# A change to a kernel

A Trainium2 kernel in Tile. Each change is traced through the code before it is run; then its result is given, and at the end why.

## The inputs

From the reference program:

~~~python
D_MODEL = 1024
BATCH = 1
SEQ = 1024
DEPTH = 1
GRID_W = 64
CTX_LEN = 256
D_BRANCH = D_MODEL // 2
NA_HEAD_DIM = 64
NA_HEADS = D_BRANCH // NA_HEAD_DIM
WIN_ROWS = 8
WIN_COLS = 16
Q_COLS = 16
BAND_COLS = min(Q_COLS + WIN_COLS, GRID_W)
SHORT_CONV_W = 3
CONF_CONV_W = 31
N_BRANCH = 3
EPS = 1e-6
NEG_INF = -1e30
A_Q = 0 * D_BRANCH
A_K = 1 * D_BRANCH
A_V = 2 * D_BRANCH
A_Z = 3 * D_BRANCH
B_B = 4 * D_BRANCH
B_C = 5 * D_BRANCH
B_V = 6 * D_BRANCH
B_Z = 7 * D_BRANCH
C_GLU = 8 * D_BRANCH
C_Z = 10 * D_BRANCH
GATES = 11 * D_BRANCH
D_IN = GATES + N_BRANCH * D_MODEL
kernel_name = 'hybrid_na_shortconv_conformer_dit'
_drawn_inputs = setup_inputs
def setup_inputs(seed: int = 0) -> dict:
    key = jax.random.key(seed)
    ks = jax.random.split(key, 20)
    def nrm(k, shape, scale):
        return jax.random.normal(k, shape, jnp.float32) * scale
    return {
        'x': nrm(ks[0], (BATCH, SEQ, D_MODEL), 1.0),
        'c': nrm(ks[1], (BATCH, D_MODEL), 1.0),
        'ctx': nrm(ks[2], (BATCH, CTX_LEN, D_MODEL), 1.0),
        'c_ctx': nrm(ks[3], (D_MODEL,), 1.0),
        'norm_g': 1.0 + nrm(ks[4], (DEPTH, D_MODEL), 0.05),
        'w_ada': nrm(ks[5], (DEPTH, D_MODEL, 3 * D_MODEL), D_MODEL ** -0.5),
        'b_ada': nrm(ks[6], (DEPTH, 3 * D_MODEL), 0.02),
        'w_in': nrm(ks[7], (DEPTH, D_MODEL, D_IN), D_MODEL ** -0.5),
        'q_norm_g': 1.0 + nrm(ks[8], (DEPTH, NA_HEAD_DIM), 0.05),
        'k_norm_g': 1.0 + nrm(ks[9], (DEPTH, NA_HEAD_DIM), 0.05),
        'rpb': nrm(ks[10], (DEPTH, NA_HEADS, 2 * WIN_ROWS - 1, 2 * WIN_COLS - 1), 0.1),
        'conv_short_w': nrm(ks[11], (DEPTH, SHORT_CONV_W, D_BRANCH), SHORT_CONV_W ** -0.5),
        'conv_conf_w': nrm(ks[12], (DEPTH, CONF_CONV_W, D_BRANCH), CONF_CONV_W ** -0.5),
        'conv_conf_b': nrm(ks[13], (DEPTH, D_BRANCH), 0.02),
        'ln_conf_g': 1.0 + nrm(ks[14], (DEPTH, D_BRANCH), 0.05),
        'ln_conf_b': nrm(ks[15], (DEPTH, D_BRANCH), 0.02),
        'w_out_a': nrm(ks[16], (DEPTH, D_BRANCH, D_MODEL), D_BRANCH ** -0.5),
        'w_out_b': nrm(ks[17], (DEPTH, D_BRANCH, D_MODEL), D_BRANCH ** -0.5),
        'w_out_c': nrm(ks[18], (DEPTH, D_BRANCH, D_MODEL), D_BRANCH ** -0.5),
        'w_o': nrm(ks[19], (DEPTH, D_MODEL, D_MODEL), D_MODEL ** -0.5),
    }
def setup_inputs(seed=0):
    import zlib
    import numpy as np
    out = dict(_drawn_inputs(seed))
    spreads = {}
    factors = {'ctx': 3.369,
     'q_norm_g': 8.0,
     'k_norm_g': 8.0,
     'rpb': 49.503,
     'conv_conf_b': 8.0,
     'ln_conf_g': 7.172,
     'ln_conf_b': 27.228}
    for name, (base, spread) in spreads.items():
        noise = np.random.default_rng([zlib.crc32(name.encode()), seed]).standard_normal(out[name].shape)
        drawn = base * np.exp(spread * noise) if base else spread * noise
        out[name] = __import__('jax').numpy.asarray(drawn.astype(out[name].dtype))
    for name, factor in factors.items():
        out[name] = (out[name] * factor).astype(out[name].dtype)
    return out
~~~

## The kernel

This version passes the check below.

~~~python
from contextlib import ExitStack
import concourse.bass as bass
import concourse.tile as tile
from concourse import mybir
from concourse._compat import with_exitstack
from concourse.masks import make_identity
F32 = mybir.dt.float32
F32R = mybir.dt.float32r
BF16 = mybir.dt.bfloat16
AF = mybir.ActivationFunctionType
ALU = mybir.AluOpType
AX = mybir.AxisListType
PSUM = bass.MemoryType.PSUM
DRAM = bass.MemoryType.DRAM
P = 128
D = 1024
KT = 8
S = 1024
L = 256
EPS = 1e-6
HD = 64
IMG_W = 48
TYPE_OFF = (0, 288, 672)
MASK_N = 960
@with_exitstack
def tile_hybrid(ctx: ExitStack, tc, x, xT, cx, cond, crow, ng, w_ada, w_gate, b_ada, wqkv, wz,
                wout, wo, qg, kg, rpbs, mask, cs, cf, cfb, lng, lnb, out, dbg=None):
    nc = tc.nc
    pe, act, dve, pool = nc.tensor, nc.scalar, nc.vector, nc.gpsimd
    cst = ctx.enter_context(tc.tile_pool(name="cst", bufs=1))
    hp_pool = ctx.enter_context(tc.tile_pool(name="hT", bufs=1))
    wp = ctx.enter_context(tc.tile_pool(name="w", bufs=9))
    dram = ctx.enter_context(tc.tile_pool(name="dram", bufs=1, space=DRAM))
    mctx = ExitStack()
    ps_m = mctx.enter_context(tc.tile_pool(name="ps_m", bufs=3, space=PSUM))
    ident = cst.tile([P, P], F32, name="ident")
    make_identity(nc, ident)
    half_neg = cst.tile([P, 8], F32, name="half_neg")
    pool.memset(half_neg, -0.5)
    def const(src, shape, name):
        t = cst.tile(shape, F32, name=name)
        nc.sync.dma_start(t, src)
        return t
    cond_t = const(cond, [P, KT, 2], "cond_t")
    ng_t = const(ng, [P, KT], "ng_t")
    b_t = const(b_ada, [P, 24], "b_t")
    qg_t = const(qg, [P, 1], "qg_t")
    kg_t = const(kg, [P, 1], "kg_t")
    def rsqrt_mean(dst, ss, n, k):
        pool.tensor_scalar(out=dst, in0=ss, scalar1=1.0 / n, scalar2=EPS, op0=ALU.mult, op1=ALU.add)
        pool.tensor_tensor(out=dst, in0=dst, in1=half_neg[:, :k], op=ALU.pow)
    def split_chunk(src, n, lo_eng):
        raw = wp.tile([P, 384], F32, tag="wr", name="wr", bufs=3)
        nc.sync.dma_start(raw[:, :n], src)
        hi = wp.tile([P, 384], F32R, tag="wh", name="wh")
        act.copy(hi[:, :n], raw[:, :n])
        lo = wp.tile([P, 384], F32R, tag="wl", name="wl")
        lo_eng.tensor_tensor(out=lo[:, :n], in0=raw[:, :n], in1=hi[:, :n].bitcast(F32), op=ALU.subtract)
        return hi, lo
    def load_w(src, kts, lo_eng):
        parts = []
        for k0 in range(0, kts, 3):
            n = min(3, kts - k0)
            hi, lo = split_chunk(src[:, k0 * P : (k0 + n) * P], n * P, lo_eng)
            for i in range(n):
                parts.append((hi[:, i * P : (i + 1) * P], lo[:, i * P : (i + 1) * P]))
        return parts
    def mm3(ps, terms):
        n = len(terms)
        for i, (ah, al, bh, bl) in enumerate(terms):
            pe.matmul(ps, ah, bh, start=i == 0, stop=False)
            pe.matmul(ps, ah, bl, start=False, stop=False)
            pe.matmul(ps, al, bh, start=False, stop=i == n - 1)
    def qkv_weights(hp):
        return [split_chunk(wqkv[hp, :, k * 384 : (k + 1) * 384], 384, (dve, pool)[k % 2]) for k in range(KT)]
    vd = [dram.tile([S, P], F32, name=f"vd{i}") for i in range(4)]
    yad = [dram.tile([P, S], F32, name=f"yad{i}") for i in range(4)]
    ud = [dram.tile([P, S], F32, name=f"ud{i}") for i in range(4)]
    zad = [dram.tile([P, S], F32, name=f"zad{i}") for i in range(4)]
    ZA, BG, CG, BV, BZ, CA, CGL, CZ, GT = 0, 4, 8, 12, 16, 20, 24, 28, 32
    B512 = [slice(0, 512), slice(512, 1024)]
    state = {}
    qg8 = cst.tile([P, 1], F32, name="qg8")
    dve.tensor_scalar(out=qg8, in0=qg_t, scalar1=HD ** -0.5, scalar2=None, op0=ALU.mult)
    kgn = cst.tile([P, 1], F32, name="kgn")
    dve.tensor_scalar(out=kgn, in0=kg_t, scalar1=-1.0, scalar2=None, op0=ALU.mult)
    def qkv(hp, w=None):
        w = w or qkv_weights(hp)
        qT = a1.tile([P, S], F32, tag="qT", name="qT")
        kT = a1.tile([P, 8, P], F32, tag="kT", name="kT")
        kcT = a1.tile([P, L], F32, tag="kcT", name="kcT")
        tms = []
        for t in range(8):
            ps = ps_m.tile([P, 512], F32, tag="m", name="ps")
            sl = slice(t * P, (t + 1) * P)
            mm3(ps[:, :384], [(hh[k][:, sl], hl[k][:, sl], w[k][0], w[k][1]) for k in range(KT)])
            tm = a1.tile([P, 256], F32, tag="tm", name="tm", bufs=6)
            norm(ps[:, :256], tm, 4)
            vt = a1.tile([P, P], F32, tag="vt", name="vt", bufs=2)
            act.copy(vt, ps[:, 256:384])
            nc.scalar.dma_start(vd[hp][sl, :], vt)
            tms.append(tm)
            if t % 4 == 3:
                hf = t // 4
                ps = ps_m.tile([P, 512], F32, tag="m", name="psq")
                v = ps.rearrange("p (b r c) -> p r b c", b=4, r=8, c=16)
                for i in range(4):
                    pe.transpose(out=v[:, 2 * i : 2 * i + 2], in_=tms[i][:, :P], identity=ident)
                act.activation(qT[:, hf * 512 : hf * 512 + 512], ps, AF.Identity, scale=qg8)
                ps = ps_m.tile([P, 512], F32, tag="m", name="psk")
                v = ps.rearrange("p (j r c) -> p r j c", j=8, r=8, c=8)
                for i in range(4):
                    pe.transpose(out=v[:, 2 * i : 2 * i + 2], in_=tms[i][:, P:], identity=ident)
                act.activation(kT[:, :, hf * HD : hf * HD + HD], ps.rearrange("p (j n) -> p j n", j=8), AF.Identity, scale=kgn)
                tms = []
        vb = a1.tile([P, 8, P], F32, tag="vb", name="vb")
        vsrc = vd[hp].rearrange("(r j c) d -> j r c d", r=16, j=8, c=8)
        for j in range(8):
            nc.sync.dma_start(vb[:, j, :], vsrc[j])
        vc = [a1.tile([P, 2, P], F32R, tag=f"vc{h}", name="vc") for h in range(2)]
        psc = [ps_m.tile([P, 512], F32, tag="m", name="psc") for t in range(2)]
        for k in range(KT):
            if k % 2 == 0:
                cht = a1.tile([P, 2, 2 * L], F32R, tag="cht", name="cht", bufs=2)
                nc.sync.dma_start(cht.bitcast(F32), chd[k : k + 2].rearrange("k p n -> p k n"))
            wh, wl = w[k][0][:, 128:384], w[k][1][:, 128:384]
            for t in range(2):
                o = psc[t][:, :256]
                a, b = cht[:, k % 2, t * P : t * P + P], cht[:, k % 2, L + t * P : L + t * P + P]
                pe.matmul(o, a, wh, start=k == 0, stop=False)
                pe.matmul(o, a, wl, start=False, stop=False)
                pe.matmul(o, b, wh, start=False, stop=k == KT - 1)
        pst_ = ps_m.tile([P, 512], F32, tag="m", name="pskc")
        for t in range(2):
            tm = a1.tile([P, 256], F32, tag="tm", name="tmc", bufs=6)
            norm(psc[t][:, :P], tm[:, :P], 2)
            pe.transpose(out=pst_[:, t * P : (t + 1) * P], in_=tm[:, :P], identity=ident)
            act.copy(tm[:, P:], psc[t][:, P:256])
            for h in range(2):
                hs = slice(h * HD, h * HD + HD)
                hi, lo = vc[h][:, t, hs], vc[h][:, t, HD - h * HD : P - h * HD]
                src = tm[:, P + h * HD : P + h * HD + HD]
                act.copy(hi, src)
                pool.tensor_tensor(out=lo, in0=src, in1=hi.bitcast(F32), op=ALU.subtract)
        act.activation(kcT, pst_[:, :L], AF.Identity, scale=kgn)
        state[hp] = (qT, kT, kcT, vb, vc)
    def norm(ps, dst, n):
        sq = a1.tile([P, 256], F32, tag="sqh", name="sqh", bufs=1)
        act.activation(sq[:, : n * HD], ps, AF.Square)
        ss = a1.tile([P, 4], F32, tag="ssh", name="ssh", bufs=3)
        dve.tensor_reduce(out=ss[:, :n], in_=sq[:, : n * HD].rearrange("p (h d) -> p h d", d=HD), axis=AX.X, op=ALU.add)
        rsqrt_mean(ss[:, :n], ss[:, :n], HD, n)
        dve.tensor_tensor(out=dst.rearrange("p (h d) -> p h d", d=HD), in0=ps.rearrange("p (h d) -> p h d", d=HD),
                          in1=ss[:, :n].rearrange("p (h o) -> p h o", o=1).broadcast_to([P, n, HD]), op=ALU.mult)
    hh = [hp_pool.tile([P, S], F32R, name=f"hh{k}") for k in range(KT)]
    hl = [hp_pool.tile([P, S], F32R, name=f"hl{k}") for k in range(KT)]
    rp = ctx.enter_context(tc.tile_pool(name="rp", bufs=6, side="right"))
    chd = dram.tile([KT, P, 2 * L], F32, name="chd")
    def tmp(name="tmp"):
        return rp.tile([P, 512], F32, tag="tmp", name=name)
    a1ctx = ExitStack()
    a1 = a1ctx.enter_context(tc.tile_pool(name="a1", bufs=1))
    A_t = cst.tile([P, KT, 2], F32, name="A_t")
    B_t = cst.tile([P, KT, 2], F32, name="B_t")
    with tc.tile_pool(name="st", bufs=1) as st, tc.tile_pool(name="ps_t", bufs=1, space=PSUM) as pst:
        sig = st.tile([P, KT, 2], F32, name="sig")
        sc_t = st.tile([P, KT, 2], F32, name="sc_t")
        s4 = st.tile([P, KT, 4], F32, name="s4")
        s4r = st.tile([P, KT, 4], F32R, name="s4r")
        act.activation(sig, cond_t, AF.Sigmoid)
        pool.memset(s4, 0.0)
        dve.tensor_tensor(out=sc_t, in0=cond_t, in1=sig, op=ALU.mult)
        dve.tensor_copy(s4[:, :, 0::2], sc_t)
        dve.tensor_copy(s4r[:, :, 0::2], sc_t)
        dve.tensor_tensor(out=s4r[:, :, 1::2], in0=sc_t, in1=s4r[:, :, 0::2].bitcast(F32), op=ALU.subtract)
        def ada(col0):
            pr = [pst.tile([4, 512], F32, tag=f"ada{b}", name=f"ada{b}") for b in range(2)]
            for k in range(KT):
                w = st.tile([P, D], F32, tag="wada", name="wada", bufs=6)
                nc.sync.dma_start(w, w_ada[k, :, col0 : col0 + D])
                if k % 8 == 7:
                    for b in range(2):
                        pe.matmul(pr[b], s4[:, k, :], w[:, b * 512 : (b + 1) * 512], start=False, stop=True)
                else:
                    for b in range(2):
                        sl = slice(b * 512, (b + 1) * 512)
                        wh = st.tile([P, 512], F32R, tag="wadah", name="wadah", bufs=2)
                        act.copy(wh, w[:, sl])
                        wl = st.tile([P, 512], F32R, tag="wadal", name="wadal", bufs=2)
                        dve.tensor_tensor(out=wl, in0=w[:, sl], in1=wh.bitcast(F32), op=ALU.subtract)
                        pe.matmul(pr[b], s4r[:, k, :], wh, start=k == 0, stop=False)
                        pe.matmul(pr[b], s4r[:, k, :], wl, start=False, stop=False)
            row = [tmp("row")[:4] for b in range(2)]
            act.copy(row[0], pr[0])
            dve.tensor_copy(row[1], pr[1])
            pt = pst.tile([P, KT, 4], F32, tag="adat", name="adat")
            for k in range(KT):
                pe.transpose(out=pt[:, k, :], in_=row[k // 4][:, k % 4 * P : k % 4 * P + P], identity=ident[:4, :4])
            return pt
        def bcast2(t):
            return t.rearrange("p (k o) -> p k o", o=1).broadcast_to([P, KT, 2])
        def load_rows(src, t):
            xt = st.tile([P, D], F32, tag="xt", name="xt", bufs=5)
            nc.sync.dma_start(xt, src[t * P : (t + 1) * P, :])
            return xt
        def normed(xt):
            sq = st.tile([P, D], BF16, tag="sq", name="sq")
            ss = st.tile([P, 1], F32, tag="ss", name="ss", bufs=2)
            act.activation(sq, xt, AF.Square, accum_out=ss)
            rs = st.tile([P, 1], F32, tag="rs", name="rs", bufs=2)
            rsqrt_mean(rs, ss, D, 1)
            dve.tensor_scalar(out=xt, in0=xt, scalar1=rs, scalar2=None, op0=ALU.mult)
            return xt
        def modulated(tiles, i, his, los, t0):
            n = len(tiles) * P
            xs = []
            for k in range(KT):
                pt = pst.tile([P, 512], F32, tag="xT", name="xT_ps", bufs=2)
                for j, xt in enumerate(tiles):
                    pe.transpose(out=pt[:, j * P : (j + 1) * P], in_=xt[:, k * P : (k + 1) * P], identity=ident)
                xh = st.tile([P, 512], F32, tag="xh", name="xh", bufs=9)
                if k % 2:
                    act.activation(xh[:, :n], pt[:, :n], AF.Identity, scale=A_t[:, k, i : i + 1])
                else:
                    dve.tensor_scalar(out=xh[:, :n], in0=pt[:, :n], scalar1=A_t[:, k, i : i + 1], scalar2=None, op0=ALU.mult)
                xs.append(xh)
            step = P if t0 == 0 and i == 0 else n
            for a, b in ((0, step), (step, n)):
                if a == b:
                    continue
                for k in range(KT):
                    sl = slice(t0 * P + a, t0 * P + b)
                    if his is None:
                        cht = st.tile([P, 2 * L], F32R, tag="chs", name="chs", bufs=3)
                        hi, lo = cht[:, :L], cht[:, L:]
                    else:
                        hi, lo = his[k][:, sl], los[k][:, sl]
                    act.activation(hi, xs[k][:, a:b], AF.Identity, bias=B_t[:, k, i : i + 1])
                    dve.scalar_tensor_tensor(out=lo, in0=xs[k][:, a:b], scalar=B_t[:, k, i : i + 1],
                                             in1=hi.bitcast(F32), op0=ALU.add, op1=ALU.subtract)
                    if his is None:
                        nc.sync.dma_start(chd[k], cht.bitcast(F32))
        x0 = [load_rows(x, t) for t in range(4)]
        for xt in x0:
            normed(xt)
        pa = ada(D)
        t1 = st.tile([P, KT, 2], F32, name="t1")
        dve.tensor_tensor(out=t1, in0=pa[:, :, 0::2], in1=bcast2(b_t[:, 8:16]), op=ALU.add)
        dve.tensor_tensor(out=t1, in0=pa[:, :, 1::2], in1=t1, op=ALU.add)
        dve.scalar_tensor_tensor(out=A_t, in0=t1, scalar=1.0, in1=bcast2(ng_t), op0=ALU.add, op1=ALU.mult)
        pb = ada(0)
        dve.tensor_tensor(out=B_t, in0=pb[:, :, 0::2], in1=bcast2(b_t[:, 0:8]), op=ALU.add)
        dve.tensor_tensor(out=B_t, in0=pb[:, :, 1::2], in1=B_t, op=ALU.add)
        modulated(x0, 0, hh, hl, 0)
        w0 = qkv_weights(0)
        x1 = [normed(load_rows(x, t)) for t in range(4, 8)]
        modulated(x1, 0, hh, hl, 4)
        xc = [normed(load_rows(cx, t)) for t in range(2)]
        modulated(xc, 1, None, None, 0)
        qkv(0, w0)
    with tc.tile_pool(name="at", bufs=1, reuse_waits="tile") as at, \
            tc.tile_pool(name="ps_s", bufs=1, space=PSUM) as ps_s, \
            tc.tile_pool(name="ps_p", bufs=2, space=PSUM) as ps_p:
        mk = []
        for hf in range(2):
            m = at.tile([P, MASK_N], BF16, name=f"mk{hf}")
            for i in range(3):
                o, n = TYPE_OFF[i], (288, 384, 288)[i]
                mt_ = at.tile([P, 384], F32, tag="bias", name="mt_", bufs=3)
                nc.sync.dma_start(mt_[:, :n], mask[hf, :, o : o + n])
                act.copy(m[:, o : o + n], mt_[:, :n])
            mk.append(m)
        pbuf = []
        for i in range(4):
            t = at.tile([P, 768], F32, name=f"pbuf{i}")
            pad = t[:, :512].rearrange("p (j m) -> p j m", j=4)
            pool.memset(pad[:, :, 96:] if i % 2 == 0 else pad[:, :, :32], 0.0)
            pbuf.append(t)
        def stacks(hp, h):
            qT, kT, kcT, vb, vc = state[hp]
            hs = slice(h * HD, h * HD + HD)
            os = slice(HD - h * HD, P - h * HD)
            qd = at.tile([P, S], F32R, tag=f"qd{h}", name="qd")
            ql = at.tile([P, S], F32R, tag=f"ql{h}", name="ql")
            ks = at.tile([P, 8, P], F32R, tag=f"ks{h}", name="ks")
            kc = at.tile([P, L], F32R, tag=f"kc{h}", name="kc")
            vs = at.tile([P, 8, P], F32R, tag=f"vs{h}", name="vs")
            dve.tensor_copy(qd[hs], qT[hs])
            dve.tensor_copy(qd[os], qT[hs])
            dve.tensor_tensor(out=ql[hs], in0=qT[hs], in1=qd[hs].bitcast(F32), op=ALU.subtract)
            act.copy(kc[hs], kcT[hs])
            dve.tensor_tensor(out=kc[os], in0=kcT[hs], in1=kc[hs].bitcast(F32), op=ALU.subtract)
            act.copy(ks[hs], kT[hs])
            dve.tensor_tensor(out=ks[os], in0=kT[hs], in1=ks[hs].bitcast(F32), op=ALU.subtract)
            act.copy(vs[:, :, hs], vb[:, :, hs])
            pool.tensor_tensor(out=vs[:, :, os], in0=vb[:, :, hs], in1=vs[:, :, hs].bitcast(F32), op=ALU.subtract)
            return qd, ql, ks, kc, vs, vc[h]
        def attend(hp):
            ya = at.tile([P, 16, 64], F32, tag="ya", name="ya", bufs=1)
            for h in range(2):
                head = 2 * hp + h
                qd, ql, ks, kc, vs, vc = stacks(hp, h)
                hs = slice(h * HD, h * HD + HD)
                os = slice(HD - h * HD, P - h * HD)
                vt = []
                for hf in range(2):
                    v = at.tile([P, 12, IMG_W], F32, tag="vimg", name="vimg", bufs=3)
                    nc.sync.dma_start(v, rpbs[head, :, 4 - 4 * hf : 16 - 4 * hf])
                    vt.append(v)
                for cb in range(4):
                    j0, j1 = max(0, 2 * cb - 1), min(8, 2 * cb + 3)
                    n = j1 - j0
                    ty = (0, 1, 1, 2)[cb]
                    jj = j0 - (2 * cb - 1)
                    pts = []
                    for hf in range(2):
                        bias = at.tile([P, 384], F32, tag="bias", name="bias", bufs=3)
                        bv = bias[:, : n * 96].rearrange("p (j r c) -> p j r c", j=n, r=12)
                        iv = vt[hf][:, :, jj * 8 : (jj + n) * 8].rearrange("p r (j c) -> p j r c", j=n)
                        mv = mk[hf][:, TYPE_OFF[ty] : TYPE_OFF[ty] + n * 96].rearrange("p (j r c) -> p j r c", j=n, r=12)
                        pool.tensor_tensor(out=bv, in0=mv, in1=iv, op=ALU.subtract)
                        sl = ps_s.tile([P, 512], F32, tag="sl", name="sl")
                        sc = ps_s.tile([P, 512], F32, tag="sc", name="sc")
                        qs = slice(hf * 512 + cb * P, hf * 512 + cb * P + P)
                        rs = slice(hf * 32, hf * 32 + 96)
                        slv = sl[:, : n * 96].rearrange("p (j m) -> p j m", j=n)
                        pe.matmul(sc[:, :L], qd[:, qs], kc, start=True, stop=False)
                        pe.matmul(sc[:, :L], ql[hs, qs], kc[hs], start=False, stop=True)
                        pe.matmul(slv, qd[:, qs], ks[:, j0:j1, rs], start=True, stop=False)
                        pe.matmul(slv, ql[hs, qs], ks[hs, j0:j1, rs], start=False, stop=True)
                        mn = at.tile([P, 4], F32, tag="mn", name="mn", bufs=4)
                        dve.tensor_reduce(out=mn[:, 0:1], in_=sc[:, :L], axis=AX.X, op=ALU.min)
                        pt = pbuf[(cb % 2) * 2 + hf]
                        pl = pt[:, :512].rearrange("p (j m) -> p j m", j=4)[:, :n, rs]
                        dve.tensor_tensor_reduce(pl, slv, bias[:, : n * 96].rearrange("p (j m) -> p j m", j=n),
                                                 1.0, mn[:, 0:1], ALU.add, ALU.min, mn[:, 1:2])
                        act.activation(pt[:, 512:768], sc[:, :L], AF.Exp, bias=mn[:, 1:2], scale=-1.0, accum_out=mn[:, 2:3])
                        act.activation(pl, pl, AF.Exp, bias=mn[:, 1:2], scale=-1.0, accum_out=mn[:, 3:4])
                        dve.tensor_tensor(out=mn[:, 0:1], in0=mn[:, 2:3], in1=mn[:, 3:4], op=ALU.add)
                        dve.reciprocal(out=mn[:, 0:1], in_=mn[:, 0:1])
                        dve.tensor_scalar(out=pl, in0=pl, scalar1=mn[:, 0:1], scalar2=None, op0=ALU.mult)
                        dve.tensor_scalar(out=pt[:, 512:768], in0=pt[:, 512:768], scalar1=mn[:, 0:1], scalar2=None, op0=ALU.mult)
                        pts.append(pt)
                    chunks = [(c * P, vs[:, j0 + c, :]) for c in range(n)] + [(512 + t * P, vc[:, t, :]) for t in range(2)]
                    py = ps_s.tile([P, 512], F32, tag="py", name="py")
                    for g in range(0, n + 2, 2):
                        m = min(2, n + 2 - g)
                        pp = ps_p.tile([P, 512], F32, tag="pp", name="pp")
                        for c in range(m):
                            o = chunks[g + c][0]
                            for hf in range(2):
                                pe.transpose(out=pp[:, c * 256 + hf * P : c * 256 + hf * P + P],
                                             in_=pts[hf][:, o : o + P], identity=ident)
                        ph = at.tile([P, 512], F32R, tag="ph", name="ph", bufs=3)
                        act.copy(ph[:, : m * 256], pp[:, : m * 256])
                        plo = at.tile([P, 512], F32R, tag="plo", name="plo", bufs=3)
                        dve.tensor_tensor(out=plo[:, : m * 256], in0=pp[:, : m * 256], in1=ph[:, : m * 256].bitcast(F32), op=ALU.subtract)
                        for c in range(m):
                            a = chunks[g + c][1]
                            cs_ = slice(c * 256, c * 256 + 256)
                            pe.matmul(py[:, :256], a, ph[:, cs_], start=g + c == 0, stop=False)
                            pe.matmul(py[:, :256], a, plo[:, cs_], start=False, stop=g + c == n + 1)
                    yl = at.tile([P, 256], F32, tag="yl", name="yl", bufs=2)
                    act.copy(yl[hs], py[os, :256])
                    dve.tensor_tensor(out=ya[hs, :, cb * 16 : cb * 16 + 16],
                                      in0=py[hs, :256].rearrange("p (r c) -> p r c", c=16),
                                      in1=yl[hs].rearrange("p (r c) -> p r c", c=16), op=ALU.add)
            nc.sync.dma_start(yad[hp], ya.rearrange("p r c -> p (r c)"))
        def glu(i):
            sg = []
            w = load_w(wz[CGL + i], KT, pool)
            for b in range(2):
                ps = ps_m.tile([P, 512], F32, tag="m", name="gps")
                mm3(ps, [(w[k][0], w[k][1], hh[k][:, B512[b]], hl[k][:, B512[b]]) for k in range(KT)])
                t = tmp("flt")
                act.activation(t, ps, AF.Sigmoid)
                sg.append(t)
            w = load_w(wz[CA + i], KT, pool)
            for b in range(2):
                ps = ps_m.tile([P, 512], F32, tag="m", name="aps")
                mm3(ps, [(w[k][0], w[k][1], hh[k][:, B512[b]], hl[k][:, B512[b]]) for k in range(KT)])
                dve.tensor_tensor(out=sg[b], in0=ps, in1=sg[b], op=ALU.mult)
                nc.sync.dma_start(ud[i][:, B512[b]], sg[b])
        def za(i):
            w = load_w(wz[ZA + i], KT, pool)
            for b in range(2):
                ps = ps_m.tile([P, 512], F32, tag="m", name="zaps")
                mm3(ps, [(w[k][0], w[k][1], hh[k][:, B512[b]], hl[k][:, B512[b]]) for k in range(KT)])
                t = tmp("flt")
                act.activation(t, ps, AF.Sigmoid)
                dve.tensor_tensor(out=t, in0=ps, in1=t, op=ALU.mult)
                nc.sync.dma_start(zad[i][:, B512[b]], t)
        for hp in range(4):
            attend(hp)
            if hp < 3:
                qkv(hp + 1)
            glu(hp)
        for i in range(4):
            za(i)
        ahead = {}
        for dm in range(2):
            w = load_w(wz[GT + dm], KT, pool)
            ahead[0, dm] = []
            for b in range(2):
                ps = ps_m.tile([P, 512], F32, tag="m", name="gps")
                mm3(ps, [(w[k][0], w[k][1], hh[k][:, B512[b]], hl[k][:, B512[b]]) for k in range(KT)])
                t = tmp("gsig")
                act.activation(t, ps, AF.Sigmoid)
                ahead[0, dm].append(t)
    mctx.close()
    a1ctx.close()
    bp = ctx.enter_context(tc.tile_pool(name="bp", bufs=1, reuse_waits="tile"))
    ps_x = ctx.enter_context(tc.tile_pool(name="ps_x", bufs=8, space=PSUM, reuse_waits="tile"))
    cnt = [0]
    def zproj(ct):
        w = load_w(wz[ct], KT, pool if ct % 2 else dve)
        banks = []
        for b in range(2):
            ps = ps_x.tile([P, 512], F32, tag="x", name="zps")
            sl = slice(b * 512, b * 512 + 512)
            mm3(ps, [(w[k][0], w[k][1], hh[k][:, sl], hl[k][:, sl]) for k in range(KT)])
            banks.append(ps)
        return banks
    def silu(ps):
        t = tmp("sg")
        act.activation(t, ps, AF.Sigmoid)
        dve.tensor_tensor(out=t, in0=ps, in1=t, op=ALU.mult)
        return t
    def split(hi, lo, src, eng):
        act.copy(hi, src)
        eng.tensor_tensor(out=lo, in0=src, in1=hi.bitcast(F32), op=ALU.subtract)
    def big(name, n=S, dt=F32):
        return bp.tile([P, n], dt, tag="big", name=name, bufs=25)
    def ytile(name):
        return big(name, dt=F32R)
    cf_t = const(cf, [P, 4, 31], "cf_t")
    cfb_t = const(cfb, [P, 4], "cfb_t")
    lng_t = const(lng, [P, 4], "lng_t")
    lnb_t = const(lnb, [P, 4], "lnb_t")
    cs_t = const(cs, [P, 4, 3], "cs_t")
    ones = cst.tile([P, P], F32, name="ones")
    pool.memset(ones, 1.0)
    onesr = cst.tile([P, P], F32R, name="onesr")
    act.copy(onesr, ones)
    cv = []
    def conv_steps():
        for i in range(4):
            u = big("upad", 1056)
            pool.memset(u[:, 0:15], 0.0)
            pool.memset(u[:, 1039:1056], 0.0)
            nc.sync.dma_start(u[:, 15:1039], ud[i])
            y = big(f"cv{i}")
            cv.append(y)
            dve.tensor_scalar(out=y, in0=u[:, 0:S], scalar1=cf_t[:, i, 0:1], scalar2=cfb_t[:, i : i + 1], op0=ALU.mult, op1=ALU.add)
            yield
            for j in range(1, 31):
                dve.scalar_tensor_tensor(out=y, in0=u[:, j : j + S], scalar=cf_t[:, i, j : j + 1], in1=y, op0=ALU.mult, op1=ALU.add)
                yield
    conv = conv_steps()
    def conv_step(n):
        for _ in range(n):
            next(conv, None)
    gate = cst.tile([P, KT], F32, name="gate")
    cr = big("cr")
    nc.sync.dma_start(cr, crow.broadcast_to([P, D]))
    crs = big("crs")
    act.activation(crs, cr, AF.Sigmoid)
    pool.tensor_tensor(out=crs, in0=crs, in1=cr, op=ALU.mult)
    for k in range(KT):
        gw = big("gw")
        nc.sync.dma_start(gw, w_gate[k])
        dve.tensor_tensor_reduce(gw, gw, crs, 1.0, 0.0, ALU.mult, ALU.add, gate[:, k : k + 1])
    dve.tensor_tensor(out=gate, in0=gate, in1=b_t[:, 16:24], op=ALU.add)
    mt = [None] * KT
    mfin = []
    def merge(br, ys):
        for dm in range(KT):
            gs = ahead.get((br, dm))
            if gs is None:
                g = zproj(GT + br * KT + dm)
            w = load_w(wout[br, dm], 4, dve if dm % 2 else pool)
            if br == 0:
                mt[dm] = big("mt")
                conv_step(8)
            if gs is None:
                gs = []
                for b in range(2):
                    t = tmp("gsig")
                    act.activation(t, g[b], AF.Sigmoid)
                    gs.append(t)
            for b in range(2):
                sl = B512[b]
                ps = ps_x.tile([P, 512], F32, tag="x", name="ops")
                mm3(ps, [(w[k][0], w[k][1], ys[k][0][:, sl], ys[k][1][:, sl]) for k in range(4)])
                if br == 0:
                    dve.tensor_tensor(out=mt[dm][:, sl], in0=ps, in1=gs[b], op=ALU.mult)
                else:
                    dve.tensor_tensor(out=gs[b], in0=ps, in1=gs[b], op=ALU.mult)
                    (pool if br == 1 else dve).tensor_tensor(out=mt[dm][:, sl], in0=mt[dm][:, sl], in1=gs[b], op=ALU.add)
            if br == 2:
                mh = big("mh", dt=F32R)
                ml = big("ml", dt=F32R)
                for b in range(2):
                    split(mh[:, B512[b]], ml[:, B512[b]], mt[dm][:, B512[b]], dve)
                mfin.append((mh, ml))
    yb_s = []
    for i in range(4):
        u = big("bu", 1026)
        pool.memset(u[:, 0:1], 0.0)
        pool.memset(u[:, 1025:1026], 0.0)
        conv_step(4)
        c = zproj(CG + i)
        cc = []
        for b in range(2):
            t = tmp("cg")
            act.copy(t, c[b])
            cc.append(t)
        conv_step(4)
        v = zproj(BV + i)
        for b in range(2):
            dve.tensor_tensor(out=u[:, 1 + b * 512 : 513 + b * 512], in0=v[b], in1=cc[b], op=ALU.mult)
        y = big("by")
        dve.tensor_scalar(out=y, in0=u[:, 0:S], scalar1=cs_t[:, i, 0:1], scalar2=None, op0=ALU.mult)
        for j in (1, 2):
            dve.scalar_tensor_tensor(out=y, in0=u[:, j : j + S], scalar=cs_t[:, i, j : j + 1], in1=y, op0=ALU.mult, op1=ALU.add)
        conv_step(4)
        g = zproj(BG + i)
        for b in range(2):
            dve.tensor_tensor(out=y[:, B512[b]], in0=g[b], in1=y[:, B512[b]], op=ALU.mult)
        conv_step(4)
        z = zproj(BZ + i)
        yh, yl_ = ytile("ybh"), ytile("ybl")
        for b in range(2):
            t = silu(z[b])
            pool.tensor_tensor(out=t, in0=t, in1=y[:, B512[b]], op=ALU.mult)
            split(yh[:, B512[b]], yl_[:, B512[b]], t, dve)
        yb_s.append((yh, yl_))
    ya_s = []
    for i in range(4):
        ya, za_ = big("yain"), big("zain")
        nc.sync.dma_start(ya, yad[i])
        nc.sync.dma_start(za_, zad[i])
        yh, yl_ = ytile("yah"), ytile("yal")
        for b in range(2):
            pool.tensor_tensor(out=ya[:, B512[b]], in0=za_[:, B512[b]], in1=ya[:, B512[b]], op=ALU.mult)
            split(yh[:, B512[b]], yl_[:, B512[b]], ya[:, B512[b]], dve)
        ya_s.append((yh, yl_))
    merge(0, ya_s)
    conv_step(200)
    def col_sums(src_fn):
        res = []
        for b in range(2):
            ps = ps_x.tile([P, 512], F32, tag="x", name="sums")
            for i in range(4):
                s = src_fn(i, b)
                hi = bp.tile([P, 512], F32R, tag="lnh", name="lnh", bufs=2)
                lo = bp.tile([P, 512], F32R, tag="lnl", name="lnl", bufs=2)
                split(hi, lo, s, dve)
                pe.matmul(ps, onesr, hi, start=i == 0, stop=False)
                pe.matmul(ps, onesr, lo, start=False, stop=i == 3)
            res.append(ps)
        return res
    sums = col_sums(lambda i, b: cv[i][:, B512[b]])
    for b in range(2):
        for i in range(4):
            dve.scalar_tensor_tensor(out=cv[i][:, B512[b]], in0=sums[b], scalar=-1.0 / 512, in1=cv[i][:, B512[b]], op0=ALU.mult, op1=ALU.add)
    def square(i, b):
        t = tmp("sq")
        act.activation(t, cv[i][:, B512[b]], AF.Square)
        return t
    sums = col_sums(square)
    var = cst.tile([P, KT], F32, name="var")
    for b in range(2):
        for t in range(4):
            j = tmp("junk")
            dve.tensor_tensor_reduce(j[:, :P], sums[b][:, t * P : (t + 1) * P], ident, 1.0, 0.0, ALU.mult, ALU.add,
                                     var[:, b * 4 + t : b * 4 + t + 1])
    rsqrt_mean(var, var, 512, KT)
    for b in range(2):
        ps = ps_x.tile([P, 512], F32, tag="x", name="rstd")
        for t in range(4):
            j = tmp("diag")
            dve.tensor_scalar(out=j[:, :P], in0=ident, scalar1=var[:, b * 4 + t : b * 4 + t + 1], scalar2=None, op0=ALU.mult)
            pe.matmul(ps[:, t * P : (t + 1) * P], ones, j[:, :P], start=True, stop=True)
        for i in range(4):
            c = cv[i][:, B512[b]]
            dve.tensor_tensor(out=c, in0=ps, in1=c, op=ALU.mult)
            dve.tensor_scalar(out=c, in0=c, scalar1=lng_t[:, i : i + 1], scalar2=lnb_t[:, i : i + 1], op0=ALU.mult, op1=ALU.add)
            t = tmp("lsg")
            act.activation(t, c, AF.Sigmoid)
            pool.tensor_tensor(out=c, in0=c, in1=t, op=ALU.mult)
    merge(1, yb_s)
    ys = []
    for i in range(4):
        z = zproj(CZ + i)
        yh, yl_ = ytile("ych"), ytile("ycl")
        for b in range(2):
            t = silu(z[b])
            pool.tensor_tensor(out=t, in0=t, in1=cv[i][:, B512[b]], op=ALU.mult)
            split(yh[:, B512[b]], yl_[:, B512[b]], t, dve)
        ys.append((yh, yl_))
    merge(2, ys)
    for dm in range(KT):
        w = load_w(wo[dm], KT, pool if dm % 2 else dve)
        xr = big("xr")
        nc.sync.dma_start(xr, xT[dm])
        for b in range(2):
            ps = ps_x.tile([P, 512], F32, tag="x", name="fin")
            sl = B512[b]
            mm3(ps, [(w[k][0], w[k][1], mfin[k][0][:, sl], mfin[k][1][:, sl]) for k in range(KT)])
            o = tmp("o")
            dve.scalar_tensor_tensor(out=o, in0=ps, scalar=gate[:, dm : dm + 1], in1=xr[:, sl], op0=ALU.mult, op1=ALU.add)
            nc.sync.dma_start(out[dm, :, sl], o)
def _mask():
    import numpy as np
    m = np.zeros((2, P, MASK_N), np.float32)
    for hf in range(2):
        for ty, cb in enumerate((0, 1, 3)):
            j0, j1 = max(0, 2 * cb - 1), min(8, 2 * cb + 3)
            r = np.arange(8)[:, None] + 8 * hf
            kr = np.arange(12)[None, :] + 4 * hf
            rs = np.clip(r - 4, 0, 8)
            okr = (kr >= rs) & (kr < rs + 8)
            c = np.arange(16)[:, None] + 16 * cb
            kc = np.arange(j0 * 8, j1 * 8)[None, :]
            st = np.clip(c - 8, 0, 48)
            okc = ((kc >= st) & (kc < st + 16)).reshape(16, j1 - j0, 8)
            ok = okr[:, None, None, :, None] & okc[None, :, :, None, :]
            n = (j1 - j0) * 96
            m[hf, :, TYPE_OFF[ty] : TYPE_OFF[ty] + n] = np.where(ok, 0.0, 1e30).reshape(P, n)
    return m
def arrays(i):
    import numpy as np
    a = {n: np.asarray(v) for n, v in i.items()}
    c = np.ascontiguousarray
    w_in, w_ada = a["w_in"][0], a["w_ada"][0]
    x = a["x"][0]
    rp = np.pad(a["rpb"][0], ((0, 0), (4, 5), (8, 9)))
    sh, sr, sc = rp.strides
    rp = np.lib.stride_tricks.as_strided(rp[:, 7:, 15:], (8, 8, 16, 16, IMG_W), (sh, -sr, -sc, sr, sc))
    return {
        "x": c(x),
        "xT": c(x.T).reshape(KT, P, S),
        "cx": c(a["ctx"][0]),
        "cond": c(np.stack([a["c"][0], a["c_ctx"]], -1).reshape(KT, P, 2).transpose(1, 0, 2)),
        "crow": c(a["c"].reshape(1, D)),
        "ng": c(a["norm_g"][0].reshape(KT, P).T),
        "w_ada": c(w_ada[:, : 2 * D]).reshape(KT, P, 2 * D),
        "w_gate": c(w_ada[:, 2 * D :].T).reshape(KT, P, D),
        "b_ada": c(a["b_ada"][0].reshape(24, P).T),
        "wqkv": c(w_in[:, :1536].reshape(KT, P, 3, 4, P).transpose(3, 1, 0, 2, 4)).reshape(4, P, KT * 384),
        "wz": c(w_in[:, 1536:].reshape(KT, P, 56, P).transpose(2, 1, 0, 3)).reshape(56, P, D),
        "wout": c(np.stack([a[n][0] for n in ("w_out_a", "w_out_b", "w_out_c")])
                  .reshape(3, 4, P, KT, P).transpose(0, 3, 2, 1, 4)).reshape(3, KT, P, 512),
        "wo": c(a["w_o"][0].reshape(KT, P, KT, P).transpose(2, 1, 0, 3)).reshape(KT, P, D),
        "qg": c(np.tile(a["q_norm_g"][0], 2).reshape(P, 1)),
        "kg": c(np.tile(a["k_norm_g"][0], 2).reshape(P, 1)),
        "rpbs": c(rp).reshape(8, P, 16, IMG_W),
        "mask": _mask(),
        "cs": c(a["conv_short_w"][0].reshape(3, 4, P).transpose(2, 1, 0)),
        "cf": c(a["conv_conf_w"][0].reshape(31, 4, P).transpose(2, 1, 0)),
        "cfb": c(a["conv_conf_b"][0].reshape(4, P).T),
        "lng": c(a["ln_conf_g"][0].reshape(4, P).T),
        "lnb": c(a["ln_conf_b"][0].reshape(4, P).T),
    }
def build(ins):
    import concourse.bacc as bacc
    nc = bacc.Bacc("TRN2", target_bir_lowering=False, num_devices=1, dynamic_dma_scratch_size=1024)
    aps = {n: nc.dram_tensor(f"in_{n}", v.shape, F32, kind="ExternalInput").ap() for n, v in ins.items()}
    out = nc.dram_tensor("out_0", (KT, P, S), F32, kind="ExternalOutput").ap()
    with tile.TileContext(nc, schedule_with_timeline_sim=True) as tc:
        tile_hybrid(tc, **aps, out=out)
    return nc
def kernel(**inputs):
    from concourse.bass_utils import run_bass_kernel_spmd
    import numpy as np
    ins = arrays(inputs)
    nc = build(ins)
    r = run_bass_kernel_spmd(nc, [{f"in_{n}": v for n, v in ins.items()}], core_ids=[0])
    return np.ascontiguousarray(r.results[0]["out_0"].reshape(D, S).T).reshape(1, S, D)
~~~

## The check

Each version is built for the chip and then run in the instruction-level simulator with its race detector on. The run must end, and the outputs must be finite and agree with the reference within bounds. A version can fail by a data race, a semaphore race, a deadlock, NaN or inf, wrong values, a read of memory that it has not written, or a refusal by the build. The simulator fills memory that was never written with NaN and refuses most reads of bytes that still belong to an earlier tile. Tile gives a tile its slot at its first write; tiles of one tag take their slots in the order in which the code first writes them, while other ready work may be reordered; a deadlock over slots is found when the kernel is built.

## Change 1, to the kernel above

~~~diff
--- before.py
+++ after.py
@@ -32,7 +32,8 @@
     wp = ctx.enter_context(tc.tile_pool(name="w", bufs=9))
     dram = ctx.enter_context(tc.tile_pool(name="dram", bufs=1, space=DRAM))
     mctx = ExitStack()
-    ps_m = mctx.enter_context(tc.tile_pool(name="ps_m", bufs=3, space=PSUM))
+    ps_m = mctx.enter_context(tc.tile_pool(name="ps_m", bufs=2, space=PSUM))
+    ps_q = mctx.enter_context(tc.tile_pool(name="ps_q", bufs=1, space=PSUM))
     ident = cst.tile([P, P], F32, name="ident")
     make_identity(nc, ident)
     half_neg = cst.tile([P, 8], F32, name="half_neg")
@@ -94,20 +95,20 @@
             ps = ps_m.tile([P, 512], F32, tag="m", name="ps")
             sl = slice(t * P, (t + 1) * P)
             mm3(ps[:, :384], [(hh[k][:, sl], hl[k][:, sl], w[k][0], w[k][1]) for k in range(KT)])
-            tm = a1.tile([P, 256], F32, tag="tm", name="tm", bufs=6)
-            norm(ps[:, :256], tm, 4)
-            vt = a1.tile([P, P], F32, tag="vt", name="vt", bufs=2)
-            act.copy(vt, ps[:, 256:384])
-            nc.scalar.dma_start(vd[hp][sl, :], vt)
+            tm = a1.tile([P, 256], F32, tag="tm", name="tm", bufs=5)
+            raw = a1.tile([P, 384], F32, tag="raw", name="raw", bufs=3)
+            act.copy(raw, ps[:, :384])
+            norm(raw[:, :256], tm, 4)
+            nc.scalar.dma_start(vd[hp][sl, :], raw[:, 256:])
             tms.append(tm)
             if t % 4 == 3:
                 hf = t // 4
-                ps = ps_m.tile([P, 512], F32, tag="m", name="psq")
+                ps = ps_q.tile([P, 512], F32, tag="q", name="psq")
                 v = ps.rearrange("p (b r c) -> p r b c", b=4, r=8, c=16)
                 for i in range(4):
                     pe.transpose(out=v[:, 2 * i : 2 * i + 2], in_=tms[i][:, :P], identity=ident)
                 act.activation(qT[:, hf * 512 : hf * 512 + 512], ps, AF.Identity, scale=qg8)
-                ps = ps_m.tile([P, 512], F32, tag="m", name="psk")
+                ps = ps_q.tile([P, 512], F32, tag="q", name="psk")
                 v = ps.rearrange("p (j r c) -> p r j c", j=8, r=8, c=8)
                 for i in range(4):
                     pe.transpose(out=v[:, 2 * i : 2 * i + 2], in_=tms[i][:, P:], identity=ident)
@@ -130,16 +131,17 @@
                 pe.matmul(o, a, wh, start=k == 0, stop=False)
                 pe.matmul(o, a, wl, start=False, stop=False)
                 pe.matmul(o, b, wh, start=False, stop=k == KT - 1)
-        pst_ = ps_m.tile([P, 512], F32, tag="m", name="pskc")
+        pst_ = ps_q.tile([P, 512], F32, tag="q", name="pskc")
         for t in range(2):
-            tm = a1.tile([P, 256], F32, tag="tm", name="tmc", bufs=6)
-            norm(psc[t][:, :P], tm[:, :P], 2)
+            tm = a1.tile([P, 256], F32, tag="tm", name="tmc", bufs=5)
+            raw = a1.tile([P, 384], F32, tag="raw", name="rawc", bufs=3)
+            act.copy(raw[:, :256], psc[t][:, :256])
+            norm(raw[:, :P], tm[:, :P], 2)
             pe.transpose(out=pst_[:, t * P : (t + 1) * P], in_=tm[:, :P], identity=ident)
-            act.copy(tm[:, P:], psc[t][:, P:256])
             for h in range(2):
                 hs = slice(h * HD, h * HD + HD)
                 hi, lo = vc[h][:, t, hs], vc[h][:, t, HD - h * HD : P - h * HD]
-                src = tm[:, P + h * HD : P + h * HD + HD]
+                src = raw[:, P + h * HD : P + h * HD + HD]
                 act.copy(hi, src)
                 pool.tensor_tensor(out=lo, in0=src, in1=hi.bitcast(F32), op=ALU.subtract)
         act.activation(kcT, pst_[:, :L], AF.Identity, scale=kgn)
@@ -304,7 +306,7 @@
                 os = slice(HD - h * HD, P - h * HD)
                 vt = []
                 for hf in range(2):
-                    v = at.tile([P, 12, IMG_W], F32, tag="vimg", name="vimg", bufs=3)
+                    v = at.tile([P, 12, IMG_W], F32, tag="vimg", name="vimg", bufs=2)
                     nc.sync.dma_start(v, rpbs[head, :, 4 - 4 * hf : 16 - 4 * hf])
                     vt.append(v)
                 for cb in range(4):
@@ -399,18 +401,19 @@
             za(i)
         ahead = {}
         for dm in range(2):
-            w = load_w(wz[GT + dm], KT, pool)
-            ahead[0, dm] = []
+            w = load_w(wz[GT + KT + dm], KT, pool)
+            ahead[1, dm] = []
             for b in range(2):
                 ps = ps_m.tile([P, 512], F32, tag="m", name="gps")
                 mm3(ps, [(w[k][0], w[k][1], hh[k][:, B512[b]], hl[k][:, B512[b]]) for k in range(KT)])
                 t = tmp("gsig")
                 act.activation(t, ps, AF.Sigmoid)
-                ahead[0, dm].append(t)
+                ahead[1, dm].append(t)
     mctx.close()
     a1ctx.close()
     bp = ctx.enter_context(tc.tile_pool(name="bp", bufs=1, reuse_waits="tile"))
-    ps_x = ctx.enter_context(tc.tile_pool(name="ps_x", bufs=8, space=PSUM, reuse_waits="tile"))
+    ps_x = ctx.enter_context(tc.tile_pool(name="ps_x", bufs=6, space=PSUM, reuse_waits="tile"))
+    ps_l = ctx.enter_context(tc.tile_pool(name="ps_l", bufs=2, space=PSUM, reuse_waits="tile"))
     cnt = [0]
     def zproj(ct):
         w = load_w(wz[ct], KT, pool if ct % 2 else dve)
@@ -430,7 +433,7 @@
         act.copy(hi, src)
         eng.tensor_tensor(out=lo, in0=src, in1=hi.bitcast(F32), op=ALU.subtract)
     def big(name, n=S, dt=F32):
-        return bp.tile([P, n], dt, tag="big", name=name, bufs=25)
+        return bp.tile([P, n], dt, tag="big", name=name, bufs=24)
     def ytile(name):
         return big(name, dt=F32R)
     cf_t = const(cf, [P, 4, 31], "cf_t")
@@ -479,7 +482,7 @@
             if gs is None:
                 g = zproj(GT + br * KT + dm)
             w = load_w(wout[br, dm], 4, dve if dm % 2 else pool)
-            if br == 0:
+            if br == 1:
                 mt[dm] = big("mt")
                 conv_step(8)
             if gs is None:
@@ -492,11 +495,11 @@
                 sl = B512[b]
                 ps = ps_x.tile([P, 512], F32, tag="x", name="ops")
                 mm3(ps, [(w[k][0], w[k][1], ys[k][0][:, sl], ys[k][1][:, sl]) for k in range(4)])
-                if br == 0:
+                if br == 1:
                     dve.tensor_tensor(out=mt[dm][:, sl], in0=ps, in1=gs[b], op=ALU.mult)
                 else:
                     dve.tensor_tensor(out=gs[b], in0=ps, in1=gs[b], op=ALU.mult)
-                    (pool if br == 1 else dve).tensor_tensor(out=mt[dm][:, sl], in0=mt[dm][:, sl], in1=gs[b], op=ALU.add)
+                    (pool if br == 0 else dve).tensor_tensor(out=mt[dm][:, sl], in0=mt[dm][:, sl], in1=gs[b], op=ALU.add)
             if br == 2:
                 mh = big("mh", dt=F32R)
                 ml = big("ml", dt=F32R)
@@ -535,22 +538,14 @@
             pool.tensor_tensor(out=t, in0=t, in1=y[:, B512[b]], op=ALU.mult)
             split(yh[:, B512[b]], yl_[:, B512[b]], t, dve)
         yb_s.append((yh, yl_))
-    ya_s = []
-    for i in range(4):
-        ya, za_ = big("yain"), big("zain")
-        nc.sync.dma_start(ya, yad[i])
-        nc.sync.dma_start(za_, zad[i])
-        yh, yl_ = ytile("yah"), ytile("yal")
-        for b in range(2):
-            pool.tensor_tensor(out=ya[:, B512[b]], in0=za_[:, B512[b]], in1=ya[:, B512[b]], op=ALU.mult)
-            split(yh[:, B512[b]], yl_[:, B512[b]], ya[:, B512[b]], dve)
-        ya_s.append((yh, yl_))
-    merge(0, ya_s)
+    merge(1, yb_s)
     conv_step(200)
+    def ltmp(name):
+        return bp.tile([P, 512], F32, tag="ltmp", name=name, bufs=2)
     def col_sums(src_fn):
         res = []
         for b in range(2):
-            ps = ps_x.tile([P, 512], F32, tag="x", name="sums")
+            ps = ps_l.tile([P, 512], F32, tag="l", name="sums")
             for i in range(4):
                 s = src_fn(i, b)
                 hi = bp.tile([P, 512], F32R, tag="lnh", name="lnh", bufs=2)
@@ -565,31 +560,41 @@
         for i in range(4):
             dve.scalar_tensor_tensor(out=cv[i][:, B512[b]], in0=sums[b], scalar=-1.0 / 512, in1=cv[i][:, B512[b]], op0=ALU.mult, op1=ALU.add)
     def square(i, b):
-        t = tmp("sq")
+        t = ltmp("sq")
         act.activation(t, cv[i][:, B512[b]], AF.Square)
         return t
     sums = col_sums(square)
     var = cst.tile([P, KT], F32, name="var")
     for b in range(2):
         for t in range(4):
-            j = tmp("junk")
+            j = ltmp("junk")
             dve.tensor_tensor_reduce(j[:, :P], sums[b][:, t * P : (t + 1) * P], ident, 1.0, 0.0, ALU.mult, ALU.add,
                                      var[:, b * 4 + t : b * 4 + t + 1])
     rsqrt_mean(var, var, 512, KT)
     for b in range(2):
-        ps = ps_x.tile([P, 512], F32, tag="x", name="rstd")
+        ps = ps_l.tile([P, 512], F32, tag="l", name="rstd")
         for t in range(4):
-            j = tmp("diag")
+            j = ltmp("diag")
             dve.tensor_scalar(out=j[:, :P], in0=ident, scalar1=var[:, b * 4 + t : b * 4 + t + 1], scalar2=None, op0=ALU.mult)
             pe.matmul(ps[:, t * P : (t + 1) * P], ones, j[:, :P], start=True, stop=True)
         for i in range(4):
             c = cv[i][:, B512[b]]
             dve.tensor_tensor(out=c, in0=ps, in1=c, op=ALU.mult)
             dve.tensor_scalar(out=c, in0=c, scalar1=lng_t[:, i : i + 1], scalar2=lnb_t[:, i : i + 1], op0=ALU.mult, op1=ALU.add)
-            t = tmp("lsg")
+            t = ltmp("lsg")
             act.activation(t, c, AF.Sigmoid)
             pool.tensor_tensor(out=c, in0=c, in1=t, op=ALU.mult)
-    merge(1, yb_s)
+    ya_s = []
+    for i in range(4):
+        ya, za_ = big("yain"), big("zain")
+        nc.sync.dma_start(ya, yad[i])
+        nc.sync.dma_start(za_, zad[i])
+        yh, yl_ = ytile("yah"), ytile("yal")
+        for b in range(2):
+            pool.tensor_tensor(out=ya[:, B512[b]], in0=za_[:, B512[b]], in1=ya[:, B512[b]], op=ALU.mult)
+            split(yh[:, B512[b]], yl_[:, B512[b]], ya[:, B512[b]], dve)
+        ya_s.append((yh, yl_))
+    merge(0, ya_s)
     ys = []
     for i in range(4):
         z = zproj(CZ + i)
~~~

### Trace

1. Hunks in order.
- `ps_m` goes from 3 to 2 banks; new `ps_q` has 1 bank.
- `qkv` latent loop: `tm` 6→5; `vt` is replaced by `raw` [P,384] with bufs=3; `norm` and the `vd` DMA read `raw`; `psq` and `psk` move to tag "q".
- `qkv` context part: `pskc` moves to tag "q"; `rawc` takes tag "raw"; `src` reads `raw`.
- `vimg` 3→2.
- `ahead` now holds gates GT+8 and GT+9 under keys (1,0), (1,1).
- `ps_x` 8→6; new `ps_l` has 2 banks.
- `big` 25→24.
- `merge`: branch 1 creates `mt` and steps the conv; branch 0 adds on pool.
- `merge(1, yb_s)` runs first; new tag `ltmp` [P,512] with bufs=2; `sums` and `rstd` move to `ps_l`; `ya_s` and `merge(0)` move after the layer norm.

2. PSUM banks. `st` phase: ps_m 2 + ps_q 1 + ada0, ada1, adat 3 + xT 2 = 8. Attention: 3 + sl, sc, py 3 + pp 2 = 8. Last phase: `mctx.close()` frees both early pools, then 6 + 2 = 8. The Trainium skill, "PSUM — Partial Sum Buffer", gives 8 banks per partition, so each phase fits exactly.

3. Tags "m" and "q". Is a slot held by a reader that needs a later tile of the same tag?
- Latent `ps` has one reader, `act.copy(raw, ps[:, :384])`.
- At t=3 `psq` is freed by the `qT` activation, then `psk` takes the single slot and is freed by the `kT` activation. t=7 repeats this.
- `psc[0]` and `psc[1]` accumulate together over k=0..7 and take both "m" slots; both are freed by the `rawc` copies.
- `pskc` sits in "q", whose previous holder, the t=7 `psk`, depends on nothing later.
- `glu`, `za` and the `ahead` loop free each `ps` with readers that need only `tmp` tiles.
No cycle arises on these tags.

4. `tm` and `raw`. Tiles t=0..3 of `tm` live until the `psk` transposes, four slots; t=4 takes the fifth; t=5 waits for those transposes, which need only t=0..3. `raw` is freed by `norm` and the `vd` DMA.
- The DMA source `raw[:, 256:]` is SBUF, 128 columns, written by the full copy, matching `vd[hp][sl, :]`.
- `rawc` is written on [:256]; it is read on [:128] by `norm` and on [128:192], [192:256] as `src`.
- `tmc` is read only on [:P], which `norm` writes.
- `norm`'s last multiply now has two SBUF inputs, both starting at partition 0, so they share a quadrant. The pool subtract reads SBUF only.
Every read has its writer.

5. SBUF in the `st` phase, bytes per partition.
- `a1` change: tm −1024, vt −1024, raw +4608, net +2560.
- hT 65536; wp (9+9+3)×1536 = 32256; rp 12288; cst about 2900.
- `st`: wada 24576, wadah and wadal 8192, xt 20480, sq 2048, xh 18432, chs 6144, small about 600 = 80472.
- `a1`: qT 4096, kT 4096, kcT 1024, tm 5120, raw 4608, vb 4096, vc 2048, cht 8192, sqh 1024, ssh about 100 = 34404.
- Sum about 227,860.
The Trainium skill, "SBUF — State Buffer", gives 224 KiB = 229,376 active per partition. The build sets a 1024-byte DMA scratch, leaving 228,352. The margin is about 500 bytes if `cst` counts its later tiles (`ones`, `onesr`, `cf_t`), and about 2,000 if not. It fits by the count, though padding of small tiles is only estimated here.

6. Attention phase. Base 112,980 + `a1` 34,404. `at`: mk 3840, bias 4608, pbuf 12288, stacks 2×17408 = 34816, ya 4096, vimg 2×2304 = 4608, ph and plo 12288, yl 2048, mn about 130 = 78,722. Total 226,106, inside the limit; `vimg` gives back 2304 of the 2560. The two `vimg` tiles of a head are freed by the cb=3 pool subtracts, so the next head's loads merely wait.

7. Last phase. big 24×4224 = 101,376 (sized by `upad`, 1056 floats), lnh and lnl 8192, ltmp 4096 = 113,664, plus 112,980 = 226,644. That leaves about 1,700 bytes.

8. `ahead` tiles and tag "tmp" (6 slots). Four `gsig` tiles are held until `merge(1)` at dm=0,1, leaving two slots. In the `yb` loop `cc[0]`, `cc[1]` take both and are freed by the `u` multiplies; the two `silu` tiles follow and are freed by `split`. The gate index matches `zproj(GT + br * KT + dm)` for br=1: 32+8+dm. `merge(0)` finds no `ahead` entry and projects GT+dm itself. The values are unchanged apart from the order of summation.

9. Tag "big" with 24 slots, in write order.
- `cr`, `crs` and `gw`×8 are short-lived.
- Conv steps number 31 per i; the `yb` loop makes 16 per trip. Steps 1–31 are i=0, step 32 (end of yb trip 1) opens i=1, step 63 (trip 3) opens i=2.
- After the loop: `ybh`/`ybl` 8, cv0–2, upad2 = 12.
- `merge(1)`: 8 steps per dm; step 94 falls in dm=3 and opens upad3, cv3; step 124 is in dm=7. Peak 8 + 8 `mt` + 4 cv + upad3 = 21.
- After `merge(1)`: `mt` 8 + cv 4 = 12.
- `ya_s` trip 3: 12 + 6 + `yain`, `zain`, `yah`, `yal` = 22.
- After `merge(0)`: 12; the `ys` loop raises it to 20, and cv frees to 16.
- `merge(2)`: each dm adds two tiles and frees one. At dm=7: ys 8 + `mh`/`ml` 14 + mt7 = 23, and `mh` makes 24. Does `ml` deadlock as the 25th? The `ys` tiles are last read by the `mm3` of dm=7, which needs no new big tile, so eight slots open before `ml` is written. At dm=6: 8 + 12 + 2 + 2 = 24, exactly full.
- `xr` follows with 16 live.
The tag never needs a 25th slot at once.

10. `mt` first write. `merge(1)` is now called first and writes `mt[dm][:, sl]` for both halves before `merge(0)` and `merge(2)` add to it.

11. `ps_l` and `ltmp`.
- First `sums` pair fills both slots and is freed by the mean subtraction.
- The second pair reads squares of that result and is freed by the `junk` reduces.
- `rstd` needs `var`, which needs those reduces.
- Each `ltmp` tile is freed by its own consumer: `sq` by `split`, `junk` at once, `diag` by its matmul, `lsg` by the pool multiply.
- `ps_x` holds g[0], g[1] and two `ops` at most per dm, four of six.
All of these chains point backwards in program order.

12. Weighing. No race, unwritten read or slot cycle appears. The nearest risk is SBUF space in the `st` phase, a margin of 500 to 2,000 bytes, which would show as a refusal by the build. Next is the exactly full `big` tag in `merge(2)`, relieved by the last `mm3` on `ys`. The riskiest new access is `src = raw[:, P + h * HD : ...]`, closed by `act.copy(raw[:, :256], psc[t][:, :256])`. The version is expected to pass.

Verdict before the run: it passes the check (chance of passing: 66 in 100).

### Result

The version passed the check.

## Why change 1 passed

A near version deadlocked:

~~~text
DeadlockException: Deadlock detected!
Tile mt_7999 (needed by I-8025, InstTensorTensor from kernel.py::499) is waiting for a slot of tag 'big' of pool 'bp' (bufs=24); all of that tag's slots are held by cv0_6250, cv1_6803, cv2_7441, cv3_7883, mt_7586, mt_7635, mt_7752, mt_7873, yah_7530, yah_7542, yah_7554, yah_7566, yal_7531, yal_7543, yal_7555, yal_7567, ybh_6551, ybh_6873, ybh_7190, ybh_7512, ybl_6552, ybl_6874, ybl_7191, ybl_7513.
Tile zps_8300 (needed by I-8301, InstMatmult from kernel.py::72) is waiting for a slot of tag 'x' of pool 'ps_x' (bufs=6); all of that tag's slots are held by ops_8012, ops_8026, ops_8133, ops_8147, ops_8254, ops_8268.
[cut]
~~~

From that version to this one (the hunks that bear on the fault; 3 others are left out):

~~~diff
--- before.py
+++ after.py
@@ -483,5 +483,5 @@
                 g = zproj(GT + br * KT + dm)
             w = load_w(wout[br, dm], 4, dve if dm % 2 else pool)
-            if br == 0:
+            if br == 1:
                 mt[dm] = big("mt")
                 conv_step(8)
@@ -539,15 +539,5 @@
             split(yh[:, B512[b]], yl_[:, B512[b]], t, dve)
         yb_s.append((yh, yl_))
-    ya_s = []
-    for i in range(4):
-        ya, za_ = big("yain"), big("zain")
-        nc.sync.dma_start(ya, yad[i])
-        nc.sync.dma_start(za_, zad[i])
-        yh, yl_ = ytile("yah"), ytile("yal")
-        for b in range(2):
-            pool.tensor_tensor(out=ya[:, B512[b]], in0=za_[:, B512[b]], in1=ya[:, B512[b]], op=ALU.mult)
-            split(yh[:, B512[b]], yl_[:, B512[b]], ya[:, B512[b]], dve)
-        ya_s.append((yh, yl_))
-    merge(0, ya_s)
+    merge(1, yb_s)
     conv_step(200)
     def ltmp(name):
@@ -595,5 +585,15 @@
             act.activation(t, c, AF.Sigmoid)
             pool.tensor_tensor(out=c, in0=c, in1=t, op=ALU.mult)
-    merge(1, yb_s)
+    ya_s = []
+    for i in range(4):
+        ya, za_ = big("yain"), big("zain")
+        nc.sync.dma_start(ya, yad[i])
+        nc.sync.dma_start(za_, zad[i])
+        yh, yl_ = ytile("yah"), ytile("yal")
+        for b in range(2):
+            pool.tensor_tensor(out=ya[:, B512[b]], in0=za_[:, B512[b]], in1=ya[:, B512[b]], op=ALU.mult)
+            split(yh[:, B512[b]], yl_[:, B512[b]], ya[:, B512[b]], dve)
+        ya_s.append((yh, yl_))
+    merge(0, ya_s)
     ys = []
     for i in range(4):
~~~

The tightest place is tag "big", cut to `bufs=24`. The rule comes from the code and the message: a tile waits for a slot of its tag, and the build finds a deadlock when every holder is freed only by work behind that tile.

The near version built `ya_s` and ran `merge(0, ya_s)` while `yb_s` still waited for `merge(1, yb_s)`. Its message lists 8 `ybh`/`ybl`, 8 `yah`/`yal`, cv0 to cv3 and four `mt`, which is 24. A fifth tile, `mt_7999`, waits. The `yah`/`yal` tiles are read up to dm=7, the `ybh`/`ybl` tiles only in the later merge, and cv through the layer norm and up to the `ys` loop. Six `ops` tiles, whose readers write `mt_7999` and the `mt` tiles after it, then fill all six "x" slots and block `zps_8300`, so the `mm3` of dm=7 that would free `yah`/`yal` never runs. Tile found this while building, so no program resulted.

This version calls `merge(1, yb_s)` straight after the `yb` loop, and `if br == 1:` creates `mt` there. The peak is 8 + 8 + 4 cv plus one `upad`, at most 21. `ya_s` is built after the `yb` tiles are freed and reaches 22. `merge(2, ys)` fills 24, and its last `mm3` frees `ys`.

The original kernel used the near version's order with `bufs=25`. The recount gives 8 + 8 + 8 + 4 cv = 28 there, but with 25 slots the `mt` left waiting is that of dm=5. The `ops` tiles of dm=5 to 7 then take six of the eight "x" slots and their `gsig` tiles the six "tmp" slots, so the `mm3` of dm=7 still runs and frees `yah`/`yal`. The pass settles nothing about the chip.

The trace in hindsight. Step 9 decided it: its counts of 21, 22 and 24 cover the tag on which the near version deadlocked.

Step 8 stands. Step 9 overcounts, each time on the safe side: in program order `merge(1)` peaks at 20, not 21, because upad3 is last read before mt7 is first written, the `ys` loop peaks at 17, not 20, because each trip frees its cv tile, and dm=7 of `merge(2)` peaks at 23, not 24, because both its `mm3` come before `mh` is first written.

Steps 5 to 7 rested on estimates: `cst` "about 2900", the small tiles, and a limit of 228,352 formed from the 1024-byte scratch. The printed sums add up to 227,856, 226,106 and 226,644. The result settles that doubt: the build found the space. It also settles that a full "big" tag in `merge(2)` and two free "tmp" slots cause no deadlock. The trace never ran its count on the old merge order.

To carry over. When a change lowers `bufs` of a shared tag or reorders the phases that use it, count the live tiles of that tag at each first write, and check that a full tag has a holder whose last reader needs no new tile of that tag, directly or through the slots of another tag.
